# Transformer trunk with gated token mixing, dilated attention, MLPs, RMS norms

A Trainium2 kernel in Tile, and a series of changes to it. Each change is traced through the code, then its result is given.

The kernel keeps activations as eight feature tiles `h[k]` of 128 partitions by 1024 tokens and computes its large products with float32r matmuls on high and low parts, three per product. A gated mixing layer comes first, then MLP and attention stages whose weights and partial results pass through SBUF pools and DRAM tiles, and last a normalised store to `outT`. PSUM is divided into three `mm` banks for long products and five `at` banks for sums, transposes and attention. Tile places the semaphores and the slots, while the PE instructions keep the order in which the code traces them. The `Flow` object decides, by an estimated PE time, where generators such as `spatial` and `final` put their instructions between the main matmuls.

## The inputs

The reference program's inputs, by name, type and shape:

~~~text
x: float32 [1, 1024, 1024]
mix_norm_g: float32 [2, 1024]
mlp_norm_g: float32 [2, 1024]
final_norm_g: float32 [1024]
a_w_in: float32 [1, 1024, 2048]
a_ln_g: float32 [1, 1024]
a_ln_b: float32 [1, 1024]
a_w_s: float32 [1, 8, 128, 128]
a_b_s: float32 [1, 8, 128]
a_w_out: float32 [1, 1024, 1024]
b_w_qkv: float32 [1, 1024, 4608]
b_w_out: float32 [1, 512, 1024]
rel_bias: float32 [32, 24]
w_up: float32 [2, 1024, 4096]
w_down: float32 [2, 4096, 1024]
~~~

## The kernel

This version passes the check below. Parts that the changes do not touch are left out, as marked.

~~~python
from contextlib import ExitStack, nullcontext
from itertools import chain
import numpy as np
import concourse.bass as bass
import concourse.tile as tile
from concourse import mybir
from concourse._compat import with_exitstack
from concourse.masks import make_identity
F32 = mybir.dt.float32
F32R = mybir.dt.float32r
AF = mybir.ActivationFunctionType
ALU = mybir.AluOpType
PSUM = bass.MemoryType.PSUM
DRAM = bass.MemoryType.DRAM
P = 128
D = 1024
S = 1024
HALF = 512
KT = D // P
EPS = 1e-6
NEG = 1e30
BIG = 3.0e38
DIL = (1, 4, 16)
VEC = 384
def half(s):
    return slice(s * HALF, (s + 1) * HALF)
def blk(b, n=1):
    return slice(b * P, (b + n) * P)
class Event:
    def __init__(self):
        self.t = None
class Flow:
    def __init__(self):
        self.t, self.side = 0.0, []
    def add(self, gen, after=0.0):
        self.side.append([gen, (None, self.t + after)])
    def pe(self, ns):
        self.t += ns
    def ready(self, s):
        ev, at = s[1]
        if ev is None:
            return at
        return None if ev.t is None else ev.t + at
    def step(self, s):
        try:
            w = next(s[0])
            s[1] = (w[0], w[1]) if isinstance(w, tuple) else (None, self.t + w)
        except StopIteration:
            self.side.remove(s)
    def pump(self):
        while True:
            for s in self.side:
                at = self.ready(s)
                if at is not None and at <= self.t:
                    self.step(s)
                    break
            else:
                return
    def run(self, ns):
        self.t += ns
        self.pump()
    def until(self, there):
        while not there():
            at = [a for a in (self.ready(s) for s in self.side) if a is not None]
            self.t = max(self.t, min(at))
            self.pump()
    def drain(self):
        while self.side:
            at = [a for a in (self.ready(s) for s in self.side) if a is not None]
            self.t = max(self.t, min(at))
            self.pump()
ORDER = (1, 2, 0)
COL = 0.422
TRANSPOSE = 115.0
PRIO = 60
WARM = 11
MMB = 3
OPEN = 5
WHOLE = 6
FIRST = 6
LATER = (2, 4, 6)
CALM = (1600.0, 1600.0, 1200.0, 1600.0)
PREPARED = ((1, 2, 3, 4, 5, 6), (7,))
APART = 11
BESIDE = (8, 9, 10)
STEPS = (5, 3)
ROOTS = ((0, 7, 0, 1, 0), (1, 7, 0, 1, 2))
GATE, ROWS, RB = 6, 10000, 5
NARROW = 68
ASIDE = {768: (4,)}
EARLY = 4
PACE = (1700.0, 1800.0, 3000.0)
LAT = dict(sum=2600.0, rms=2600.0, tile=1600.0, gate=8500.0, soft=5500.0, turn=4200.0, fe=1300.0, v=2000.0, qk=4200.0, merge=2600.0, out=700.0, fex=3.0, ve=1600.0, vd=6000.0, ex=18000.0, ones=900.0)
@with_exitstack
def trunk(ctx: ExitStack, tc: tile.TileContext, xT, w_u, w_v, w_o, w_s, b_s, w_qkv, w_vt, w_bo, rel,
          w_up, w_dn, w_dl, vecs, onehot, outT):
    nc = tc.nc
    flow = Flow()
    const = ctx.enter_context(tc.tile_pool(name="const", bufs=1))
    slots = ctx.enter_context(tc.tile_pool(name="slots", bufs=37))
    wpool = ctx.enter_context(tc.tile_pool(name="wpool", bufs=8))
    tpool = ctx.enter_context(tc.tile_pool(name="tpool", bufs=13))
    small = ctx.enter_context(tc.tile_pool(name="small", bufs=3))
    psm = ctx.enter_context(tc.tile_pool(name="psm", bufs=MMB, space=PSUM))
    psa = ctx.enter_context(tc.tile_pool(name="psa", bufs=8 - MMB, space=PSUM))
    dram = ctx.enter_context(tc.tile_pool(name="dram", bufs=2, space=DRAM))
    ctx.enter_context(tc.manual_schedule(engines={mybir.EngineType.PE}))
    def temp():
        return tpool.tile([P, HALF], F32, tag="t", name="t")
    def spare():
        return tpool.tile([P, HALF], F32, tag="b", name="b", bufs=2)
    def rtemp():
        return tpool.tile([P, HALF], F32R, tag="t", name="tr")
    def slot(shape=(P, S), dtype=F32, name="s"):
        return slots.tile(list(shape), dtype, tag="s", name=name)
    class Pair:
        def __init__(self, t):
            self.t = t
            self.hi, self.lo = t if isinstance(t, tuple) else (t[:, 0, :], t[:, 1, :])
        def split(self, src, engine=None):
            n = src.shape[1]
            split(self.hi[:, 0:n], self.lo[:, 0:n], src, engine)
            return self
        def both(self):
            return self.hi, self.lo
    def pair(name="y"):
        return Pair(slot((P, 2, HALF), F32R, name))
    def wpair(name="wp"):
        return Pair(wpool.tile([P, 2, HALF], F32R, tag="w", name=name))
    def raw():
        return tpool.tile([P, HALF], F32, tag="r", name="r", bufs=4)
    def load(src, t=None):
        src, n = src if isinstance(src, list) else [src], 0
        t = raw() if t is None else t
        for x in src:
            nc.sync.dma_start(t[:, n:n + x.shape[1]], x)
            n += x.shape[1]
        return t[:, 0:n]
    def mm_bank():
        return psm.tile([P, HALF], F32, tag="mm", name="mm")
    def at_bank():
        return psa.tile([P, HALF], F32, tag="at", name="at")
    def matmul(out, lhsT, rhs, passes=1, **kw):
        nc.tensor.matmul(out, lhsT, rhs, **kw)
        n = 1
        for d in rhs.shape[1:]:
            n *= d
        flow.pe(max(n, 64) * COL * passes)
    def transpose(out, src):
        nc.tensor.transpose(out, src, ident)
        flow.pe(TRANSPOSE)
    vec = const.tile([P, 7, KT], F32, name="vec")
    nc.scalar.dma_start(vec, vecs)
    ident = const.tile([P, P], F32, name="ident")
    make_identity(nc, ident)
    ones = const.tile([P, P], F32, name="ones")
    nc.vector.memset(ones, 1.0)
    power = small.tile([P, 4], F32, name="power", bufs=1)
    nc.vector.memset(power, -0.5)
    warm = small.tile([P, 1], F32, name="warm", bufs=1)
    nc.scalar.activation(warm, power[:, 0:1], AF.Gelu)
    h = [slot(name="h") for k in range(KT)]
    idle = psa.tile([P, HALF], F32, tag="at", name="idle")
    for _ in range(WARM):
        nc.tensor.matmul(idle[:, 0:P], ones, ones, start=True, stop=True)
    def split(hi, lo, src, engine=None):
        return (nc.scalar.activation(hi, src, AF.Copy).ins,
                (engine or nc.vector).tensor_tensor(lo, src, hi.bitcast(F32), op=ALU.subtract).ins)
    def weight(src, own=None):
        lo = wpool.tile([P, D], F32R, tag="w", name="wlo")
        hi = wpool.tile([P, D], F32R, tag="w", name="whi")
        for i in range(2):
            split(hi[:, half(i)], lo[:, half(i)], load(src[:, half(i)], own and own()))
        return hi, lo
    def mm(bank, w, cols, x, ks=None):
        hi, lo = w
        n = len(cols)
        for k in range(n) if ks is None else ks:
            c = cols[k]
            flow.until(lambda: len(x) > k)
            matmul(bank, hi[:, c], x[k][0], start=(k == 0), stop=False)
            matmul(bank, hi[:, c], x[k][1], start=False, stop=False)
            matmul(bank, lo[:, c], x[k][0], start=False, stop=(k == n - 1))
            flow.pump()
    KCOLS = [blk(k) for k in range(KT)]
    roots = []
    def rsqrt(src, scale, out=None):
        n = src.shape[1]
        v = small.tile([P, n], F32, tag="rv", name="rv")
        nc.vector.tensor_scalar(v, src, scale, EPS, op0=ALU.mult, op1=ALU.add)
        q = small.tile([P, n], F32, tag="rq", name="rq") if out is None else out
        roots.append(nc.gpsimd.tensor_tensor(q, v, power[:, 0:n], op=ALU.pow).ins)
        return q
    class Square:
        def __init__(self, cols, first=(0,)):
            self.cols, self.acc, self.first, self.begun = cols, None, first, False
            self.n = cols.stop - cols.start
        def add(self, k):
            if k == KT - 1 and len(self.first) > 1:
                self.total()
            sq = temp()[:, 0:self.n]
            nc.scalar.activation(sq, h[k][:, self.cols], AF.Square)
            if k in self.first:
                self.acc = sq
                self.parts = [sq] if k == 0 else self.parts + [sq]
            elif k < KT - 1:
                nc.gpsimd.tensor_tensor(self.acc, self.acc, sq, op=ALU.add)
            elif self.n < HALF or len(self.first) > 1:
                self.parts.append(sq)
            else:
                nc.vector.tensor_tensor(self.acc, self.acc, sq, op=ALU.add)
        def total(self):
            x = self.parts.pop(0)
            last = not self.parts
            if not self.begun:
                self.ps = at_bank()
            for b in range(self.n // P):
                matmul(self.ps[:, b:b + 1], x[:, blk(b)], ones[:, 0:1], passes=2, start=not self.begun, stop=last,
                       skip_group_check=True)
                self.begun = True
        def sums(self):
            while len(self.parts) > 1:
                self.total()
                yield LAT["ones"] if self.n == HALF else 0
            self.total()
        def rms(self, out=None):
            with tc.high_priority(offset=PRIO):
                return rsqrt(self.ps[:, 0:self.n // P], 1.0 / D, out)
    def spread(r):
        pb = at_bank()
        for b in range(r.shape[1]):
            transpose(pb[:, blk(b)], r[:, b:b + 1].to_broadcast([P, P]))
        return pb
    def normed(sq, gi, out):
        yield from sq.sums()
        r = sq.rms()
        yield LAT["rms"]
        pb = spread(r)
        for k in range(KT):
            t = temp()
            nc.vector.scalar_tensor_tensor(t, h[k][:, sq.cols], vec[:, gi, k:k + 1], pb, op0=ALU.mult, op1=ALU.mult)
            hi, lo = pair().both()
            split(hi, lo, t)
            yield LAT["tile"]
            out.append((hi, lo))
    def start_norm(sq, gi):
        out = []
        flow.add(normed(sq, gi, out), LAT["sum"])
        return out
    def add_h(o, cols, ps):
        x = h[o][:, cols]
        nc.vector.tensor_tensor(x, x, ps, op=ALU.add)
    def both(w, cols, ys, out):
        for s in range(2):
            b = mm_bank()
            mm(b, w, cols, ys[s])
            out(s, b)
    SEVEN = (1, 5, 7, 6, 2, 3, 4)
    def three(bank, w, c, x, start, stop, own=slice(0, HALF), **kw):
        matmul(bank, w.hi[:, c], x.hi[:, own], start=start, stop=False, **kw)
        matmul(bank, w.hi[:, c], x.lo[:, own], start=False, stop=False, **kw)
        matmul(bank, w.lo[:, c], x.hi[:, own], start=False, stop=stop, **kw)
    def product(bank, w, xs, more=False):
        for k, x in enumerate(xs):
            three(bank, w, blk(k), x, not more and k == 0, k == len(xs) - 1, skip_group_check=True)
            flow.pump()
    class Weights:
        def __init__(self, src, own=None, place=None, order=(5, 6, 2, 7, 3)):
            self.own, self.place, self.order = own or raw, place or wpair, order
            self.w = {}
            self.r = {ij: load(src(*ij), self.own()) for ij in ((1, 0), (1, 1), (0, 0), (0, 1))}
        def __getitem__(self, p):
            return self.w[p]
        def split(self, p, src):
            self.w[p] = self.place().split(src)
# ... lines 276 to 290 left out
    def ahead(w):
        it = w.steps() if w else iter(())
        return lambda: next(it, None)
# ... lines 294 to 299 left out
    class Terms:
        def __init__(self):
            self.blocks = {(j, s): [] for j in range(2) for s in range(2)}
            self.t = {1: self.blocks[0, 0], 2: self.blocks[1, 0], 3: self.blocks[1, 1], 4: [], 5: [], 6: [], 7: []}
            self.kept = []
            self.there = [Event() for _ in range(4)]
        def first(self, sq, gi):
            yield from sq.sums()
            r = sq.rms()
            yield LAT["rms"]
            pb = spread(r)
            for k in range(KT):
# ... lines 312 to 319 left out
                self.blocks[k // 4, 0].append(x)
        def second(self, sq, gi):
            yield from sq.sums()
            r = sq.rms()
# ... lines 324 to 326 left out
            for k in range(4):
# ... lines 328 to 344 left out
                self.t[6].append(pair("t2").split(t2))
        def second_plain(self, sq, gi):
            yield from sq.sums()
            r = sq.rms()
# ... lines 349 to 376 left out
        def rest(self, n=3):
            for k, x in enumerate(self.kept):
                self.t[7].append(pair("t3").split(x[:, 0, :]))
                if k < n:
                    self.t[4].append(pair("t4").split(x[:, 1, :]))
        def last(self):
            t4 = temp()
            nc.gpsimd.tensor_copy(t4, self.kept[3][:, 1, :])
            return lambda: self.t[4].append(pair("t4").split(t4))
    def start_terms(sq, s, gi, terms):
        flow.add((terms.second if s else terms.first)(sq, gi), LAT["sum"])
    wd = {(i, p): dram.tile([P, 2, HALF], F32, name=f"wd{i}_{p}", bufs=1) for i in (*sum(PREPARED, BESIDE), APART) for p in SEVEN}
    def prepare(unit_list, pace):
        tt = nc.vector.tensor_tensor
        def raws(i):
            n = 3 * (i // 3 * 3 + ORDER[i % 3])
            return [load(w_qkv[n + a][:, half(b)], temp()) for a, b in ((0, 0), (1, 0), (1, 1), (0, 1))]
# ... lines 394 to 397 left out
            def put(p, src):
                hi, lo = rtemp(), rtemp()
                split(hi, lo, src)
                for e, t in enumerate((hi, lo)):
                    nc.sync.dma_start(wd[i, p][:, e, :], t.bitcast(F32))
# ... lines 403 to 419 left out
    LATE = {("dl", 0, a): w_dl[0, a] for a in range(4)}
# ... lines 421 to 423 left out
    LATE_DL = {("dl", 1, a): w_dl[1, a] for a in range(4)}
    wl = {key: dram.tile([P, 2, HALF], F32, name="wl" + "_".join(map(str, key)), bufs=1) for key in (*LATE, *LATE_DL)}
    def fetch(src):
        r = rtemp()
        return r, load(src, r.bitcast(F32))
    unsaved = []
    def save():
        for dst, t in unsaved:
            nc.sync.dma_start(dst, t.bitcast(F32))
        unsaved.clear()
    def placed(dst, held):
        lo, r = held
        hi = rtemp()
        split(hi, lo, r)
        unsaved.extend((dst[:, e, :], t) for e, t in enumerate((hi, lo)))
# ... lines 439 to 485 left out
    def late(*key, place=None):
        w = (place or wpair)()
        nc.sync.dma_start(w.t.bitcast(F32), wl[key])
        return w
    vg = {}
    wsh = slot((P, 8, P), F32R, "wsh")
    wsl = slot((P, 8, P), F32R, "wsl")
    rb = slot((P, 8, P), F32, "rb")
    rsb = slot(name="rsb")
    rs = const.tile([P, 8], F32, name="rs")
    ys = [[], []]
    sq = [Square(half(0)), Square(half(1))]
    def load_x(s, k):
        nc.sync.dma_start(h[k][:, half(s)], xT[k * P:(k + 1) * P, half(s)])
    begun = []
    def scaled(s, k):
        x, g = h[k][:, half(s)], vec[:, 0, k:k + 1]
        hi, lo = pair().both()
        if (s, k) == (0, 0):
            nc.vector.tensor_scalar(hi, x, g, None, op0=ALU.mult)
        else:
            begun.append(nc.scalar.activation(hi, x, AF.Copy, scale=g).ins)
        nc.vector.scalar_tensor_tensor(lo, x, g, hi.bitcast(F32), op0=ALU.mult, op1=ALU.subtract)
        ys[s].append((hi, lo))
        sq[s].add(k)
    def spread_rms(s):
        pb = spread(rs[:, 4 * s:4 * s + 4])
        nc.scalar.activation(rsb[:, half(s)], pb, AF.Copy)
        yield 0
    gate_raw, gate_split = [], []
    def gate_loads():
        for i in range(2):
            w3 = spare().rearrange("p (g t) -> p g t", g=4)
            nc.scalar.dma_start(w3, w_s[:, 4 * i:4 * i + 4, :])
            gate_raw.append(w3)
    def gate_weights():
        one = rtemp()[:, 0:P]
        nc.scalar.activation(one, ones, AF.Copy)
        for i, w3 in enumerate(gate_raw):
            nc.gpsimd.affine_select(w3, w3, pattern=[[0, 4], [1, P]], compare_op=ALU.is_ge, fill=0.0,
                                    base=0, channel_multiplier=-1)
            gate_split[:] = split(wsh[:, 4 * i:4 * i + 4, :], wsl[:, 4 * i:4 * i + 4, :], w3)
        yield ROWS
        for i in range(2):
            ps = at_bank()
            for e, w in enumerate((wsh, wsl)):
                matmul(ps, one, w[:, 4 * i:4 * i + 4, :], start=e == 0, stop=e == 1)
            for g in range(4):
                m = 4 * i + g
                nc.vector.scalar_tensor_tensor(rb[:, m, :], ps[:, blk(g)], vec[:, 6, m:m + 1], rb[:, m, :],
                                               op0=ALU.mult, op1=ALU.add)
            yield 1000
    v_done = [Event() for _ in range(8)]
    gated = [Event() for _ in range(8)]
    def spatial():
        for n in range(8):
            yield v_done[n], 600
            v = vg[n]
            st = small.tile([P, 2, 6], F32, tag="bn", name="bn")
            for i in range(2):
                nc.vector.bn_stats(st[:, i, :], v[:, i * HALF:(i + 1) * HALF])
            mv = small.tile([P, 2], F32, tag="mv", name="mv")
            nc.vector.bn_aggr(mv, st.rearrange("p a b -> p (a b)"))
            r = rsqrt(mv[:, 1:2], 1.0)
            parts = []
            for i in range(2):
                t, hi, lo = temp(), rtemp(), rtemp()
                c = slice(i * HALF, (i + 1) * HALF)
                nc.vector.tensor_scalar(t, v[:, c], mv[:, 0:1], r, op0=ALU.subtract, op1=ALU.mult)
                split(hi, lo, t)
                parts.append((hi, lo))
            yield LAT["gate"]
            for i in range(2):
                hi, lo = parts[i]
                ps = at_bank()
                for g in range(4):
                    o, m = ps[:, blk(g)], 4 * i + g
                    matmul(o, hi[:, blk(g)], wsh[:, m, :], start=True, stop=False)
                    matmul(o, hi[:, blk(g)], wsl[:, m, :], start=False, stop=False)
                    matmul(o, lo[:, blk(g)], wsh[:, m, :], start=False, stop=True)
                for g in range(4):
                    m = 4 * i + g
                    nc.vector.scalar_tensor_tensor(v[:, blk(m)], ps[:, blk(g)], vec[:, 5, m:m + 1], rb[:, m, :],
                                                   op0=ALU.mult, op1=ALU.add)
                yield 500
            gated[n].t = flow.t
    gelus = []
    def v_out(banks, chunks):
        for n in chunks:
            for f in range(2):
                if (n, f) in banks:
                    if n not in vg:
                        vg[n] = slot(name="vg")
                    gelus.append(nc.scalar.activation(vg[n][:, half(f)], banks.pop((n, f)), AF.Gelu,
                                                      scale=rs[:, n:n + 1]).ins)
            v_done[n].t = v_done[n].t or flow.t
    for gi, chunks in enumerate(((0, 1, 2), (3, 4, 5), (6, 7))):
        banks = {}
        for k in range(KT):
            if gi == 0:
                load_x(0, k)
                if k >= 5:
                    load_x(1, k - 5)
            if gi == 0:
                scaled(0, k)
            with tc.issue_after(roots[0] if k == 1 else gelus[5]) if gi == 1 and k else nullcontext():
                w = weight(w_v[k])
            if gi == 0:
                if k == 5:
                    with tc.issue_after(begun[1]):
                        gate_loads()
                if k == GATE:
                    gate = gate_weights()
                    flow.add(gate, next(gate))
                if k == 7:
                    with tc.issue_after(begun[RB]):
                        nc.scalar.dma_start(rb.rearrange("p m t -> p (m t)"), b_s.partition_broadcast(P))
                    with tc.issue_after(gate_split[0]), tc.issue_after(gate_split[1]):
                        for i in range(3):
                            scaled(1, i)
            if gi == 1:
                if k == 0:
                    flow.add(spatial())
                if k < 5:
                    load_x(1, k + 3)
                    scaled(1, k + 3)
            if k == 0:
                for i, n in enumerate(chunks):
                    for f in range(2):
                        banks[n, f] = mm_bank() if 2 * i + f >= 6 - MMB else at_bank()
            order = [(e, i, n, f) for i, n in enumerate(chunks) for f in range(2) for e in range(3)]
            if gi == 0 and k == 0:
                order.sort(key=lambda t: (t[0], t[3]))
            for e, i, n, f in order:
                x, c = ys[n // 4][k], blk(n % 4)
                matmul(banks[n, f], x[e == 1][:, c], w[e == 2][:, half(f)], start=(k == 0 and e == 0),
                       stop=(k == 7 and e == 2))
                if e == 2:
                    flow.pump()
                if (gi, k, i, f, e) in ROOTS:
                    for _ in sq[gi].sums():
                        pass
                    sq[gi].rms(rs[:, 4 * gi:4 * gi + 4])
                    flow.add(spread_rms(gi), 4000)
                if k == 7 and e == 2 and f == 1 and (i or gi == 2):
                    v_out(banks, chunks[:i + 1])
    def u_out(m, s, ps):
        t = temp()
        with tc.high_priority(offset=PRIO):
            nc.vector.tensor_tensor(t, ps, rsb[:, half(s)], op=ALU.mult)
        nc.scalar.activation(t, t, AF.Gelu)
        for b in range(4):
            x = vg[4 * s + b][:, blk(m)]
            nc.vector.tensor_tensor(x, x, t[:, blk(b)], op=ALU.mult)
    def u_split(s):
        out = []
        for m in range(8):
            hi, lo = pair().both()
            for b in range(4):
                split(hi[:, blk(b)], lo[:, blk(b)], vg[4 * s + b][:, blk(m)])
            out.append((hi, lo))
        return out
# ... lines 648 to 675 left out
    def hidden_tile(k, what):
        if (k, what) not in hidden:
            hidden[k, what] = dram.tile([P, HALF], F32, tag=f"hid{k}_{what}", name=f"hid{k}_{what}", bufs=1)
        return hidden[k, what]
    def kept(k, terms):
        for what, t in terms.items():
            nc.sync.dma_start(hidden_tile(k, what), t)
    def squared(t, src=None):
        nc.scalar.activation(t, t if src is None else src, AF.Relu)
        nc.scalar.activation(t, t, AF.Square)
    def hidden_terms(q, c11, c21, c12, c22, t2, store=True):
        t3 = spare()
        nc.vector.tensor_tensor(t3, c22, c12, op=ALU.subtract)
# ... lines 689 to 698 left out
        def up_weights(q):
            return Weights(lambda i, j: w_up[layer, q, i, j])
        tiles = [(q, i) for q in range(2) for i in range(2)]
        c = {}
        def held_terms(q):
            hidden_terms(q, c[q, 0, 0], c[q, 1, 0], c[q, 0, 1], c[q, 1, 1], c[q, 0, 0])
# ... lines 705 to 782 left out
            def more():
                forward()
                calls[0] += 1
                if q >= OPEN and calls[0] in LATER:
                    save()
                    next(coming_late[layer], None)
                if q == 15 and calls[0] == 7:
                    save()
# ... lines 791 to 842 left out
    class Down:
        def __init__(self, layer):
            self.layer = layer
            self.order = [14, *range(14)]
            self.x = {k: {} for k in self.order}
            self.u = {}
            self.todo = [(t % 4, range(max(0, t - 3), min(t, 14) + 1)) for t in range(18)]
            self.todo[13], self.todo[17] = (1, range(10, 13)), (1, range(13, 15))
# ... lines 851 to 860 left out
        def take(self, k, src, which):
            for p in which:
                self.x[k][p] = pair("hx").split(src[p])
# ... lines 864 to 870 left out
        def inputs(self, t, which):
            k = self.order[t] if t < 15 else 0
            if k:
                self.take(k, {p: load(hidden_tile(k, p), temp()) for p in which}, which)
        def run(self, w):
            for t, (a, ks) in enumerate(self.todo):
# ... lines 877 to 882 left out
                def xs(p):
                    return [self.x[self.order[k]][p] for k in ks]
                def add(i, s, src, engine=nc.vector):
                    return engine.tensor_tensor(hs[i, s], hs[i, s], src, op=ALU.add).ins
# ... lines 887 to 917 left out
                then(nc.vector.tensor_tensor(self.u[a], self.u[a], b, op=ALU.add).ins, 6)
                product(a_, w[2], xs(2), True)
                then(add(0, 0, a_), 2)
                product(d, w[3], xs(3), True)
                then(add(0, 1, d), 3)
                if t >= 14:
                    for i, s in ((1, 1), (0, 1)):
                        add(i, s, self.u[a], nc.gpsimd)
                product(e, w[4], xs(4), True)
                self.emptied = add(1, 0, e)
                then(self.emptied, 4)
                if t >= 14:
                    add(1, 0, self.u[a], nc.gpsimd)
                w = wn
        def ends(self, s):
            if s == 0:
                self.xe = {}
                self.we = [late("dl", self.layer, a, place=lambda: pair("we")) for a in range(4)]
            for j in range(2):
                self.xe[j, s] = pair("xe").split(load(hidden_tile(15, (j, s)), temp()))
        def close(self, last, stored=None):
            for cols, after in last:
                s, n = cols.start // HALF, cols.stop - cols.start
                own = slice(cols.start - s * HALF, cols.stop - s * HALF)
                sq = Square(cols) if n == HALF else Square(cols, (0, 5, 6))
                for o in range(8):
                    b = mm_bank()
                    for j in range(2):
                        three(b[:, 0:n], self.we[o % 4], blk(2 * (o // 4) + j), self.xe[j, s], j == 0, j == 1, own)
                        flow.pump()
                    add_h(o, cols, b[:, 0:n])
                    if stored:
                        nc.sync.dma_start(stored[o][s], h[o][:, cols])
                    sq.add(o)
                after(sq, self.emptied)
    tab = small.tile([33, 24], F32, name="tab", bufs=1)
    nc.vector.memset(tab[32:33, :], NEG)
    nc.scalar.dma_start(tab[0:32, :], rel)
    tabs = [small.tile([33, 24], F32R, name=f"tab{e}", bufs=1) for e in range(2)]
    split(*tabs, tab)
    bvec = dram.tile([8, 3, VEC], F32, name="bvec", bufs=1)
    def bias_rows():
        for g in range(3):
# ... lines 961 to 963 left out
            oh = rtemp()
            nc.scalar.activation(oh[0:33, 0:VEC], raw[0:33, 0:VEC], AF.Copy)
            yield 6000
            ps = at_bank()
            for e, t in enumerate(tabs):
                matmul(ps[0:8, 0:VEC], t[:, 8 * g:8 * g + 8], oh[0:33, 0:VEC], start=e == 0, stop=e == 1)
            bv = temp()
            nc.vector.tensor_copy(bv[0:8, 0:VEC], ps[0:8, 0:VEC])
            nc.sync.dma_start(bvec[:, g, :], bv[0:8, 0:VEC])
    def value_weights(r, place=None):
        return [late("vt", k) if ("vt", k) in LATE and r == 0 else (place or wpair)().split(load(w_vt[r, k]))
                for k in range(KT)]
# ... lines 976 to 978 left out
    hd = [[dram.tile([P, HALF], F32, name=f"hd{m}_{s}", bufs=1) for s in range(2)] for m in range(KT)]
# ... lines 980 to 1000 left out
    def bias_turn(rev, w):
        t = spare().rearrange("p (a b) -> p a b", a=2)
        src = rev[:, 0:2 * w]
        nc.vector.tensor_copy(t[:, :, 0:w], bass.AP(tensor=src.tensor, offset=src.offset + w - 1,
                                                    ap=[list(src.ap[0]), [w, 2], [-1, w]]))
        return t
    def permuted(t, s, g):
# ... lines 1008 to 1011 left out
        return t.rearrange("p (r q) -> p q r", r=d)[:, s * n:(s + 1) * n, :]
    def own(t, g):
        return t if g == 0 else t.rearrange("p (q r) -> p q r", r=DIL[g])
    units = [(hp, g) for hp in range(4) for g in ORDER]
    NU = len(units)
    class Unit:
        pass
    U = []
    for hp, g in units:
        u = Unit()
        u.hp, u.g = hp, g
        u.qk, u.scored, u.v, u.pv = Event(), Event(), Event(), Event()
        U.append(u)
    merged = {(hp, i): Event() for hp in range(4) for i in range(2)}
    rested = [Event() for hp in range(4)]
    valued = {(hp, i): Event() for hp in range(4) for i in range(2)}
    vd = [dram.tile([S, 4, 4, 64], F32, name=f"vd{r}", bufs=1) for r in range(3)]
    unit_w = [{} for _ in range(NU)]
    lead, vloads = [], {}
    AHEAD = 7
    def unit_weights():
        tt = nc.vector.tensor_tensor
        for i, w in enumerate(unit_w):
            if (i, 1) in wd:
                for p in (1, 5, 6, 2, 7, 3, 4):
                    t = wpool.tile([P, 2, HALF], F32R, tag="w", name="wp")
                    lead[:] = [nc.sync.dma_start(t.bitcast(F32), wd[i, p]).ins]
                    w[p] = Pair(t)
                    yield
# ... lines 1041 to 1043 left out
            def put(p, src):
                w[p] = wpair().split(src)
# ... lines 1046 to 1061 left out
    def more():
        if next(coming, 1) == 1:
            next(ending, None)
# ... lines 1065 to 1071 left out
    VSEQ = (1, 2, 5, 6, 7, 3, 4)
# ... lines 1073 to 1112 left out
        def added(x, bank):
            t = temp()
            nc.vector.tensor_tensor(t, x, bank, op=ALU.add)
            return t
# ... lines 1117 to 1177 left out
    def place(g, kb):
        return (kb % 2, kb // 2) if g == 1 else (kb // 4, kb % 4)
    def unit_qk(i):
# ... lines 1181 to 1189 left out
        def place_of(m, s):
            if m not in qk:
                qk[m] = [slot((P, S), F32R, f"{'qk'[m]}{e}") for e in range(2)]
            return [permuted(t, s, g) for t in qk[m]]
        def halves(m, s, src):
            hi, lo = place_of(m, s)
            sc = -0.125 if m == 0 else 1.0
            with tc.high_priority(offset=PRIO):
                nc.scalar.activation(hi, src, AF.Copy, scale=sc)
                nc.vector.scalar_tensor_tensor(lo, src, sc, hi.bitcast(F32), op0=ALU.mult, op1=ALU.subtract)
        def total(x0, x1, t=None):
            t = temp() if t is None else t
            with tc.high_priority(offset=PRIO):
                nc.vector.tensor_tensor(t, x0, x1, op=ALU.add)
            return t
        def copied(out, src):
            with tc.high_priority(offset=PRIO):
                nc.scalar.activation(out, src, AF.Copy)
            return out
        a = mm_bank()
        product(a, w[1], x[1])
        more()
        sums = copied(mm_bank(), a)
        d = mm_bank()
        product(d, w[5], x[5])
        more()
        k1 = copied(temp(), d)
        product(sums, w[6], x[6], True)
        more()
        q1 = copied(temp(), sums)
        product(a, w[2], x[2], True)
        more()
        halves(0, 0, own(a, g))
        product(sums, w[7], x[7], True)
        more()
        if i > 0:
            flow.until(lambda: U[i - 1].scored.t is not None)
        if i < NU - 1:
            U[i + 1].bias = bias_turn(*U[i + 1].rev)
        halves(1, 1, own(total(k1, sums, k1), g))
        product(d, w[3], x[3], True)
        more()
        halves(0, 1, own(total(q1, d, q1), g))
        product(sums, w[4], x[4], True)
        more()
        halves(1, 0, own(sums, g))
        u.q, u.k = qk[0], qk[1]
        u.qk.t = flow.t
# ... lines 1238 to 1246 left out
    def scores(u, j):
        keys, at, width = geometry(u.g, j)
        sb = [at_bank(), at_bank()]
        for i in range(2):
            kc = blk(*keys[i])
            c = slice(at[i], at[i] + keys[i][1] * P)
            for a, b in ((0, 0), (0, 1), (1, 0)):
# ... lines 1254 to 1270 left out
        return ps
    def turned(u, j, ps, last=False):
        _, _, width = geometry(u.g, j)
        out = []
# ... lines 1275 to 1313 left out
    calm = [0.0]
    def turn_for(after):
        while flow.t < calm[0]:
            yield calm[0] - flow.t
        calm[0] = flow.t + after
    def scorer():
        for n, (i, j) in enumerate(seq):
            u = U[i]
            if j == 0:
                yield u.qk, LAT["qk"]
                u.st = small.tile([P, 8, 2, 2], F32, tag=f"st{u.g}", name=f"st{u.g}", bufs=2)
# ... lines 1325 to 1364 left out
    def exchange(u):
        g = u.g
        sc = dram.tile([S, 4], F32, tag=f"sc{g}", name=f"sc{g}")
# ... lines 1368 to 1375 left out
        e = small.tile([P, 8, 2, 2], F32, tag=f"ex{g}", name=f"ex{g}", bufs=1)
# ... lines 1377 to 1381 left out
    def merge(hp, i):
# ... lines 1383 to 1389 left out
        mn = small.tile([P, 4, 2], F32, tag="mn", name="mn", bufs=2)
        nc.vector.tensor_tensor(mn, e[0][:, :, :, 0], e[1][:, :, :, 0], op=ALU.min)
        nc.vector.tensor_tensor(mn, mn, e[2][:, :, :, 0], op=ALU.min)
        f = small.tile([P, 3, 4, 2], F32, tag="f", name="f", bufs=2)
# ... lines 1394 to 1396 left out
        dn = small.tile([P, 4, 2], F32, tag="dn", name="dn", bufs=2)
        d2 = small.tile([P, 4, 2], F32, tag="d2", name="d2", bufs=2)
        nc.vector.tensor_tensor(dn, f[:, 0], e[0][:, :, :, 1], op=ALU.mult)
        for g in (1, 2):
            nc.vector.tensor_tensor(d2, f[:, g], e[g][:, :, :, 1], op=ALU.mult)
            nc.vector.tensor_tensor(dn, dn, d2, op=ALU.add)
        nc.vector.reciprocal(dn, dn)
        for g in range(3):
            nc.vector.tensor_tensor(f[:, g], f[:, g], dn, op=ALU.mult)
        quick.__exit__(None, None, None)
        yield LAT["merge"]
        def factors(g):
            fe = temp()
            with tc.high_priority(offset=PRIO):
                nc.scalar.activation(fe.rearrange("p (b a c) -> p b a c", b=4, a=2),
                                     f[:, g, :, :, None].to_broadcast([P, 4, 2, 64]), AF.Copy)
            return fe
        def spread_factors(fe):
            pb = at_bank()
            for b in range(4):
                transpose(pb[:, blk(b)], fe[:, blk(b)])
            return pb
        rest = None
        fe_ns = LAT["fe"] * (2.2 if hp == 3 else LAT["fex"])
        for g in (1, 2):
            fe = factors(g)
            if g == 2 and hp == 3:
                mine = factors(0)
            yield fe_ns
            if hp < 3:
                yield from turn_for(CALM[3])
            pb = spread_factors(fe)
            t = temp()
            with tc.issue_after(whole[hp, 0]) if hp == 3 and (hp, 0) in whole else nullcontext():
                nc.vector.tensor_tensor(own(t, g), permuted(us_[g].N, i, g), own(pb, g), op=ALU.mult)
            if rest is None:
                rest = t
            else:
# ... lines 1435 to 1442 left out
        N = us_[0].N[:, half(i)]
# ... lines 1444 to 1451 left out
    def split_N(hp, i):
        N = [u for u in U if u.hp == hp and u.g == 0][0].N[:, half(i)]
        if hp < 3:
            od = dram.tile([P, 2, HALF], F32, name=f"od{hp}_{i}", bufs=1)
# ... lines 1456 to 1463 left out
    def outs_load(hp, i):
        t = slot((P, 2, HALF), F32R, "o")
        nc.sync.dma_start(t.bitcast(F32), kept_outs[hp, i])
        outs[hp, i] = Pair(t)
    wbo = {}
    def proj_load(hp, b):
        wbo[hp, b] = late("bo", hp, b)
    def h_load(s, ms):
        for m in ms:
            if s == 0:
                h[m] = slot(name="h")
            nc.sync.dma_start(h[m][:, half(s)], hd[m][s])
# ... lines 1476 to 1478 left out
        def behind(load, *args):
            with tc.issue_after(vloads[NU - 2]):
                load(*args)
# ... lines 1482 to 1499 left out
        yield
        for hp in range(2):
            behind(outs_load, hp, 1)
        behind(h_load, 1, range(8))
        yield
    ending = end_loads()
    def project(i, hps, after=None, ms=range(KT)):
        held, ms = {}, list(ms)
        def begin(m):
            held[m] = mm_bank()
            if not after:
                nc.scalar.activation(held[m], h[m][:, half(i)], AF.Copy)
        def leave(m, b):
            nc.scalar.activation(h[m][:, half(i)], b, AF.Copy)
        left = None
        begin(ms[0])
        for n, m in enumerate(ms):
            b = held.pop(m)
            for hp in hps:
                three(b, wbo[hp, m // 4], blk(m % 4), outs[hp, i], bool(after) and hp == hps[0], hp == hps[-1],
                      skip_group_check=True)
                if hp == hps[0]:
                    if left:
                        leave(*left)
                        left = None
                    if n + 1 < len(ms):
                        begin(ms[n + 1])
                flow.pump()
            if after:
                add_h(m, half(i), b)
                after(m)
            else:
                left = m, b
            yield
        if left:
            leave(*left)
# ... lines 1536 to 1555 left out
    for _ in project(0, [3], sq[0].add, range(FIRST)):
        pass
    if FIRST < KT:
        for _ in project(0, range(4), sq[0].add, range(FIRST, KT)):
            pass
    start_terms(sq[0], 0, 3, terms)
# ... lines 1562 to 1567 left out
    for _ in project(1, [3], sq[1].add, range(WHOLE)):
        pass
    if WHOLE < KT:
        for _ in project(1, range(4), sq[1].add, range(WHOLE, KT)):
            pass
    start_terms(sq[1], 1, 3, terms)
    for q, i, j in order[6:]:
        first[q][i, j] = late("up", q, i, j)
    quarter = lambda i: slice(i * 256, (i + 1) * 256)
    def final(sq):
        yield from sq.sums()
        r = sq.rms()
        yield LAT["rms"]
        pb = spread(r)
        n = HALF // sq.n
        out = outT.rearrange("(k p) t -> p k t", p=P)
        aside = ASIDE.get(sq.cols.start, ())
        if aside:
            copied = temp()[:, 0:sq.n]
            nc.scalar.activation(copied, pb[:, 0:sq.n], AF.Copy)
        for k in range(0, KT, n):
            t = temp().rearrange("p (k t) -> p k t", k=n)
            for i in range(n):
                x, g = h[k + i][:, sq.cols], vec[:, 4, k + i:k + i + 1]
                if k in aside:
                    nc.scalar.activation(t[:, i, :], x, AF.Copy, scale=g)
                    nc.gpsimd.tensor_tensor(t[:, i, :], t[:, i, :], copied, op=ALU.mult)
                else:
                    nc.vector.scalar_tensor_tensor(t[:, i, :], x, g, pb[:, 0:sq.n], op0=ALU.mult, op1=ALU.mult)
            nc.sync.dma_start(out[:, k:k + n, sq.cols], t)
            yield LAT["out"]
    def finish(sq, emptied):
        flow.add(final(sq), LAT["sum"])
    mlp(1, terms, first, [(half(0), finish), (quarter(2), finish), (quarter(3), finish)])
    flow.drain()
def _bucket(d):
    n_buckets, exact, far = 32, 16, 2048
    nf = np.maximum(d, 1).astype(np.float32)
    large = exact + (np.log(nf / np.float32(exact)) / np.float32(np.log(far / exact))
                     * np.float32(n_buckets - exact)).astype(np.int32)
    return np.where(d < exact, d, np.minimum(large, n_buckets - 1))
# ... lines 1609 to 1616 left out
def _stationary(w):
    k, m = w.shape
    return np.ascontiguousarray(w.reshape(k // P, P, m // P, P).transpose(2, 1, 0, 3).reshape(m // P, P, k))
def kernel(**inputs):
# ... lines 1621 to 1650 left out
    for name, v in arrays.items():
        v = np.ascontiguousarray(v)
        maps[f"in_{name}"] = v
        args.append(nc.dram_tensor(f"in_{name}", v.shape, mybir.dt.from_np(v.dtype), kind="ExternalInput").ap())
    args.append(nc.dram_tensor("outT", (D, S), F32, kind="ExternalOutput").ap())
# ... lines 1656 to 1660 left out
~~~

## The check

Each version is built for the chip and then run in the instruction-level simulator with its race detector on. The run must end, and the outputs must be finite and agree with the reference within bounds. A version can fail by a data race (a PSUM bank conflict among them), a semaphore race, a deadlock, NaN or inf, wrong values, a read of memory that it has not written, or a refusal by the build. The simulator fills memory that was never written with NaN and refuses most reads of bytes that still belong to an earlier tile. Tile gives a tile its slot at its first write; tiles of one tag take their slots in the order in which the code first writes them, while other ready work may be reordered; a deadlock over slots is found when the kernel is built.

## Change 1, to the kernel above

~~~diff
--- before.py
+++ after.py
@@ -155,10 +155,10 @@
     make_identity(nc, ident)
     ones = const.tile([P, P], F32, name="ones")
     nc.vector.memset(ones, 1.0)
-    power = small.tile([P, 4], F32, name="power", bufs=1)
-    nc.vector.memset(power, -0.5)
-    warm = small.tile([P, 1], F32, name="warm", bufs=1)
-    nc.scalar.activation(warm, power[:, 0:1], AF.Gelu)
+    scalars = small.tile([P, 2], F32, name="scalars", bufs=1)
+    eps, warm = scalars[:, 0:1], scalars[:, 1:2]
+    nc.vector.memset(eps, EPS)
+    nc.scalar.activation(warm, eps, AF.Copy)
     h = [slot(name="h") for k in range(KT)]
     idle = psa.tile([P, HALF], F32, tag="at", name="idle")
     for _ in range(WARM):
@@ -186,20 +186,30 @@
     roots = []
     def rsqrt(src, scale, out=None):
         n = src.shape[1]
+        sd = small.tile([P, n], F32, tag="sd", name="sd")
+        roots.append(nc.scalar.activation(sd, src, AF.Sqrt, bias=eps, scale=scale).ins)
         v = small.tile([P, n], F32, tag="rv", name="rv")
         nc.vector.tensor_scalar(v, src, scale, EPS, op0=ALU.mult, op1=ALU.add)
+        r = small.tile([P, n], F32, tag="rr", name="rr")
+        nc.vector.reciprocal(r, sd)
+        a = small.tile([P, n], F32, tag="ra", name="ra")
+        nc.vector.tensor_tensor(a, r, v, op=ALU.mult)
+        nc.vector.scalar_tensor_tensor(a, a, -0.5, r, op0=ALU.mult, op1=ALU.mult)
         q = small.tile([P, n], F32, tag="rq", name="rq") if out is None else out
-        roots.append(nc.gpsimd.tensor_tensor(q, v, power[:, 0:n], op=ALU.pow).ins)
+        nc.vector.scalar_tensor_tensor(q, a, 1.5, r, op0=ALU.add, op1=ALU.mult)
         return q
     class Square:
         def __init__(self, cols, first=(0,)):
             self.cols, self.acc, self.first, self.begun = cols, None, first, False
             self.n = cols.stop - cols.start
+            self.x = [None] * KT
+        def tile(self, k):
+            return h[k][:, self.cols] if self.x[k] is None else self.x[k]
         def add(self, k):
             if k == KT - 1 and len(self.first) > 1:
                 self.total()
             sq = temp()[:, 0:self.n]
-            nc.scalar.activation(sq, h[k][:, self.cols], AF.Square)
+            nc.scalar.activation(sq, self.tile(k), AF.Square)
             if k in self.first:
                 self.acc = sq
                 self.parts = [sq] if k == 0 else self.parts + [sq]
@@ -940,12 +950,24 @@
                 s, n = cols.start // HALF, cols.stop - cols.start
                 own = slice(cols.start - s * HALF, cols.stop - s * HALF)
                 sq = Square(cols) if n == HALF else Square(cols, (0, 5, 6))
+                hold = n < HALF and cols.stop == S
+                def begin(o):
+                    b = mm_bank() if o < 6 else at_bank()
+                    for i in range(2):
+                        sq.x[o + i] = b[:, i * n:(i + 1) * n]
+                        nc.scalar.activation(sq.x[o + i], h[o + i][:, cols], AF.Copy)
+                if hold:
+                    begin(0)
                 for o in range(8):
-                    b = mm_bank()
+                    b = sq.x[o] if hold else mm_bank()[:, 0:n]
+                    if hold and o % 2 == 0 and o < 6:
+                        begin(o + 2)
                     for j in range(2):
-                        three(b[:, 0:n], self.we[o % 4], blk(2 * (o // 4) + j), self.xe[j, s], j == 0, j == 1, own)
+                        three(b, self.we[o % 4], blk(2 * (o // 4) + j), self.xe[j, s], j == 0 and not hold, j == 1, own,
+                              skip_group_check=hold)
                         flow.pump()
-                    add_h(o, cols, b[:, 0:n])
+                    if not hold:
+                        add_h(o, cols, b)
                     if stored:
                         nc.sync.dma_start(stored[o][s], h[o][:, cols])
                     sq.add(o)
@@ -1584,16 +1606,18 @@
         aside = ASIDE.get(sq.cols.start, ())
         if aside:
             copied = temp()[:, 0:sq.n]
-            nc.scalar.activation(copied, pb[:, 0:sq.n], AF.Copy)
+            with tc.high_priority(offset=PRIO):
+                nc.scalar.activation(copied, pb[:, 0:sq.n], AF.Copy)
         for k in range(0, KT, n):
             t = temp().rearrange("p (k t) -> p k t", k=n)
             for i in range(n):
-                x, g = h[k + i][:, sq.cols], vec[:, 4, k + i:k + i + 1]
+                x, g = sq.tile(k + i), vec[:, 4, k + i:k + i + 1]
                 if k in aside:
                     nc.scalar.activation(t[:, i, :], x, AF.Copy, scale=g)
                     nc.gpsimd.tensor_tensor(t[:, i, :], t[:, i, :], copied, op=ALU.mult)
                 else:
-                    nc.vector.scalar_tensor_tensor(t[:, i, :], x, g, pb[:, 0:sq.n], op0=ALU.mult, op1=ALU.mult)
+                    nc.vector.scalar_tensor_tensor(t[:, i, :], x, g, pb[:, 0:sq.n] if sq.x[0] is None else copied,
+                                                   op0=ALU.mult, op1=ALU.mult)
             nc.sync.dma_start(out[:, k:k + n, sq.cols], t)
             yield LAT["out"]
     def finish(sq, emptied):
~~~

The change computes `rsqrt` with a ScalarE square root and a VectorE correction, and keeps the last quarter's sums in PSUM, where matmuls add onto copied `h`. Two things are to be checked: whether the written-bits are set on every column `begin` fills before `three` accumulates there, and whether every later reader of those columns takes `sq.tile` instead of `h`.

`close` runs `quarter(2)` just before `quarter(3)`. Its eight groups each write `b[:, 0:n]` of an `mm_bank()`, `n` being 256, and start with `start=True`. The Trainium skill's page on PSUM states that such a matmul clears the bits of the whole 2 KiB bank; only written columns are set again. Each group leaves columns 256 to 511 clear. `final` takes only `at_bank()` tiles, so these are the last `mm` users before `quarter(3)`. In `quarter(3)`, `begin(0)`, `begin(2)` and `begin(4)` hold all three `mm` slots until `final`, so at least one bank has a clear upper half. `begin` fills it by ScalarE, which by the same page sets no bits. `j == 0 and not hold` is false, so the odd tile's first matmul finds clear bits and overwrites the copied `h`.

`Square.add` reads `self.tile(k)` and `final` reads `sq.tile(k + i)`, with `copied` in place of `pb`. Both readers do take the PSUM columns. They square and normalise an odd tile that holds the product alone, so tokens 768 to 1023 lose the residual there and get a wrong norm.

Verdict: it gives wrong values.

Result: the version gave wrong values.

~~~text
output 0 (1, 1024, 1024): relative error 3.216e-01 (under 2e-2 is asked for); farthest at (0, 1015, 503): 0.1662300080060959 for -4.474081993103027
~~~

## Change 2, to the kernel above

~~~diff
--- before.py
+++ after.py
@@ -155,10 +155,10 @@
     make_identity(nc, ident)
     ones = const.tile([P, P], F32, name="ones")
     nc.vector.memset(ones, 1.0)
-    power = small.tile([P, 4], F32, name="power", bufs=1)
-    nc.vector.memset(power, -0.5)
-    warm = small.tile([P, 1], F32, name="warm", bufs=1)
-    nc.scalar.activation(warm, power[:, 0:1], AF.Gelu)
+    scalars = small.tile([P, 2], F32, name="scalars", bufs=1)
+    eps, warm = scalars[:, 0:1], scalars[:, 1:2]
+    nc.vector.memset(eps, EPS)
+    nc.scalar.activation(warm, eps, AF.Copy)
     h = [slot(name="h") for k in range(KT)]
     idle = psa.tile([P, HALF], F32, tag="at", name="idle")
     for _ in range(WARM):
@@ -186,15 +186,25 @@
     roots = []
     def rsqrt(src, scale, out=None):
         n = src.shape[1]
+        sd = small.tile([P, n], F32, tag="sd", name="sd")
+        roots.append(nc.scalar.activation(sd, src, AF.Sqrt, bias=eps, scale=scale).ins)
         v = small.tile([P, n], F32, tag="rv", name="rv")
         nc.vector.tensor_scalar(v, src, scale, EPS, op0=ALU.mult, op1=ALU.add)
+        r = small.tile([P, n], F32, tag="rr", name="rr")
+        nc.vector.reciprocal(r, sd)
+        a = small.tile([P, n], F32, tag="ra", name="ra")
+        nc.vector.tensor_tensor(a, r, v, op=ALU.mult)
+        nc.vector.scalar_tensor_tensor(a, a, -0.5, r, op0=ALU.mult, op1=ALU.mult)
         q = small.tile([P, n], F32, tag="rq", name="rq") if out is None else out
-        roots.append(nc.gpsimd.tensor_tensor(q, v, power[:, 0:n], op=ALU.pow).ins)
+        nc.vector.scalar_tensor_tensor(q, a, 1.5, r, op0=ALU.add, op1=ALU.mult)
         return q
     class Square:
         def __init__(self, cols, first=(0,)):
             self.cols, self.acc, self.first, self.begun = cols, None, first, False
             self.n = cols.stop - cols.start
+            self.x = [None] * KT
+        def tile(self, k):
+            return h[k][:, self.cols] if self.x[k] is None else self.x[k]
         def add(self, k):
             if k == KT - 1 and len(self.first) > 1:
                 self.total()
~~~

The change replaces the GPSIMD power in `rsqrt` with a ScalarE square root, a reciprocal and a correction step, and gives `Square` a list `x` and a method `tile`. Two things are to be checked: whether the chain through `sd`, `r` and `a` leaves the inverse root in `q`, and whether the ScalarE work that `issue_after(roots[0])` orders can always proceed.

`sd` is the root of src·scale + `eps`, and `nc.vector.memset(eps, EPS)` fills `eps`; `v` holds the same sum without the root. `r` is 1/`sd`. `a` becomes r·v, then −0.5·v·r², and `q` becomes (a + 1.5)·r, which is r·(1.5 − 0.5·v·r²): one Newton step towards the inverse root of `v`. `sd`, `r` and `a` have their own tags in `small`, three slots each, and are read only inside this chain, so no later reader holds them. `q` carries the inverse root.

The first `rsqrt` call is `sq[0].rms` at `(0, 7, 0, 1, 0)`, so `roots[0]` is a ScalarE square root traced while `gi` is 0. At `gi` 1, `k` 1, the block traces `weight(w_v[k])`, and its two `AF.Copy` writes of `hi` go behind that root. The root waits for four PE matmuls into `ps`, which finds a slot because `gi` 0's banks hold three of the five `at` slots. PE keeps traced order, and the `gi` 0 matmuls in front read `gi` 0's `w` and `ys[0]`, and the four themselves read `acc` and `ones`, never the later `hi`. No circle closes, and the copies proceed.

Verdict: it passes the check.

Result: the version passed the check.

## Change 3, on top of change 2

~~~diff
--- before.py
+++ after.py
@@ -85,7 +85,7 @@
 BESIDE = (8, 9, 10)
 STEPS = (5, 3)
 ROOTS = ((0, 7, 0, 1, 0), (1, 7, 0, 1, 2))
-GATE, ROWS, RB = 6, 10000, 5
+GATE, ROWS, RB, SPREAD = 6, 10000, 5, 10000
 NARROW = 68
 ASIDE = {768: (4,)}
 EARLY = 4
@@ -158,7 +158,9 @@
     scalars = small.tile([P, 2], F32, name="scalars", bufs=1)
     eps, warm = scalars[:, 0:1], scalars[:, 1:2]
     nc.vector.memset(eps, EPS)
-    nc.scalar.activation(warm, eps, AF.Copy)
+    power = small.tile([P, 4], F32, name="power", bufs=1)
+    nc.vector.memset(power, -0.5)
+    nc.scalar.activation(warm, eps, AF.Gelu)
     h = [slot(name="h") for k in range(KT)]
     idle = psa.tile([P, HALF], F32, tag="at", name="idle")
     for _ in range(WARM):
@@ -184,10 +186,16 @@
             flow.pump()
     KCOLS = [blk(k) for k in range(KT)]
     roots = []
-    def rsqrt(src, scale, out=None):
+    def rsqrt(src, scale, out=None, power_of=True):
         n = src.shape[1]
+        if power_of:
+            v = small.tile([P, n], F32, tag="rv", name="rv")
+            nc.vector.tensor_scalar(v, src, scale, EPS, op0=ALU.mult, op1=ALU.add)
+            q = small.tile([P, n], F32, tag="rq", name="rq") if out is None else out
+            roots.append(nc.gpsimd.tensor_tensor(q, v, power[:, 0:n], op=ALU.pow).ins)
+            return q
         sd = small.tile([P, n], F32, tag="sd", name="sd")
-        roots.append(nc.scalar.activation(sd, src, AF.Sqrt, bias=eps, scale=scale).ins)
+        nc.scalar.activation(sd, src, AF.Sqrt, bias=eps, scale=scale)
         v = small.tile([P, n], F32, tag="rv", name="rv")
         nc.vector.tensor_scalar(v, src, scale, EPS, op0=ALU.mult, op1=ALU.add)
         r = small.tile([P, n], F32, tag="rr", name="rr")
@@ -209,7 +217,7 @@
             if k == KT - 1 and len(self.first) > 1:
                 self.total()
             sq = temp()[:, 0:self.n]
-            nc.scalar.activation(sq, h[k][:, self.cols], AF.Square)
+            nc.scalar.activation(sq, self.tile(k), AF.Square)
             if k in self.first:
                 self.acc = sq
                 self.parts = [sq] if k == 0 else self.parts + [sq]
@@ -950,12 +958,24 @@
                 s, n = cols.start // HALF, cols.stop - cols.start
                 own = slice(cols.start - s * HALF, cols.stop - s * HALF)
                 sq = Square(cols) if n == HALF else Square(cols, (0, 5, 6))
+                hold = n < HALF and cols.stop == S
+                def begin(o):
+                    b = mm_bank() if o < 6 else at_bank()
+                    for i in range(2):
+                        sq.x[o + i] = b[:, i * n:(i + 1) * n]
+                        nc.scalar.activation(sq.x[o + i], h[o + i][:, cols], AF.Copy)
+                if hold:
+                    begin(0)
                 for o in range(8):
-                    b = mm_bank()
+                    b = sq.x[o] if hold else mm_bank()[:, 0:n]
+                    if hold and o % 2 == 0 and o < 6:
+                        begin(o + 2)
                     for j in range(2):
-                        three(b[:, 0:n], self.we[o % 4], blk(2 * (o // 4) + j), self.xe[j, s], j == 0, j == 1, own)
+                        three(b, self.we[o % 4], blk(2 * (o // 4) + j), self.xe[j, s], j == 0 and not hold, j == 1, own,
+                              skip_group_check=hold)
                         flow.pump()
-                    add_h(o, cols, b[:, 0:n])
+                    if not hold:
+                        add_h(o, cols, b)
                     if stored:
                         nc.sync.dma_start(stored[o][s], h[o][:, cols])
                     sq.add(o)
@@ -1594,16 +1614,18 @@
         aside = ASIDE.get(sq.cols.start, ())
         if aside:
             copied = temp()[:, 0:sq.n]
-            nc.scalar.activation(copied, pb[:, 0:sq.n], AF.Copy)
+            with tc.high_priority(offset=PRIO):
+                nc.scalar.activation(copied, pb[:, 0:sq.n], AF.Copy)
         for k in range(0, KT, n):
             t = temp().rearrange("p (k t) -> p k t", k=n)
             for i in range(n):
-                x, g = h[k + i][:, sq.cols], vec[:, 4, k + i:k + i + 1]
+                x, g = sq.tile(k + i), vec[:, 4, k + i:k + i + 1]
                 if k in aside:
                     nc.scalar.activation(t[:, i, :], x, AF.Copy, scale=g)
                     nc.gpsimd.tensor_tensor(t[:, i, :], t[:, i, :], copied, op=ALU.mult)
                 else:
-                    nc.vector.scalar_tensor_tensor(t[:, i, :], x, g, pb[:, 0:sq.n], op0=ALU.mult, op1=ALU.mult)
+                    nc.vector.scalar_tensor_tensor(t[:, i, :], x, g, pb[:, 0:sq.n] if sq.x[0] is None else copied,
+                                                   op0=ALU.mult, op1=ALU.mult)
             nc.sync.dma_start(out[:, k:k + n, sq.cols], t)
             yield LAT["out"]
     def finish(sq, emptied):
~~~

The change makes the GPSIMD power the default in `rsqrt` again and accumulates the last quarter's output in PSUM banks preloaded from `h`. Two things are to be checked: whether the banks held in `sq.x` get slots without blocking a later `mm_bank` or `at_bank` tile, and whether both halves of each bank have their written-bits set when `three` first adds to them.

`psm` has three slots and `psa` five. `begin(0)`, `begin(2)` and `begin(4)` take the three `mm` slots, which `quarter(2)` gives back through `add_h`; `begin(6)` takes one `at` slot. With `hold` true, `mm_bank()[:, 0:n]` is not evaluated, and each `Square` with its `final` takes only `at` tiles: one for `ps`, one for `pb`. Those of `half(0)` and `quarter(2)` are free again once VectorE has read them, and the bank of `begin(6)` holds one slot. Nothing blocks.

The eight groups of `quarter(2)` each wrote 256 columns with `start=True`. By the Trainium skill's page on PSUM this clears the bits of all 512 columns of the bank and sets only the 256 written. The held banks fill all three `mm` slots at once, so at least one inherits a clear upper half. The copies in `begin` run on ScalarE, and only TensorE changes these bits. `three` gets `j == 0 and not hold`, which is false. The lower half adds onto `h`; the upper half's first matmul overwrites it. `sq.tile` of that odd tile then holds the product without `h`, and both the sum of squares and the output for tokens 768 to 1023 are wrong.

Verdict: it gives wrong values.

Result: the version gave wrong values.

~~~text
output 0 (1, 1024, 1024): relative error 3.216e-01 (under 2e-2 is asked for); farthest at (0, 1015, 503): 0.16623005270957947 for -4.474081993103027
~~~

## Change 4, on top of change 2

~~~diff
--- before.py
+++ after.py
@@ -85,7 +85,7 @@
 BESIDE = (8, 9, 10)
 STEPS = (5, 3)
 ROOTS = ((0, 7, 0, 1, 0), (1, 7, 0, 1, 2))
-GATE, ROWS, RB = 6, 10000, 5
+GATE, ROWS, RB, SPREAD = 6, 10000, 5, 10000
 NARROW = 68
 ASIDE = {768: (4,)}
 EARLY = 4
@@ -158,7 +158,9 @@
     scalars = small.tile([P, 2], F32, name="scalars", bufs=1)
     eps, warm = scalars[:, 0:1], scalars[:, 1:2]
     nc.vector.memset(eps, EPS)
-    nc.scalar.activation(warm, eps, AF.Copy)
+    power = small.tile([P, 4], F32, name="power", bufs=1)
+    nc.vector.memset(power, -0.5)
+    nc.scalar.activation(warm, eps, AF.Gelu)
     h = [slot(name="h") for k in range(KT)]
     idle = psa.tile([P, HALF], F32, tag="at", name="idle")
     for _ in range(WARM):
@@ -184,10 +186,16 @@
             flow.pump()
     KCOLS = [blk(k) for k in range(KT)]
     roots = []
-    def rsqrt(src, scale, out=None):
+    def rsqrt(src, scale, out=None, power_of=True):
         n = src.shape[1]
+        if power_of:
+            v = small.tile([P, n], F32, tag="rv", name="rv")
+            nc.vector.tensor_scalar(v, src, scale, EPS, op0=ALU.mult, op1=ALU.add)
+            q = small.tile([P, n], F32, tag="rq", name="rq") if out is None else out
+            roots.append(nc.gpsimd.tensor_tensor(q, v, power[:, 0:n], op=ALU.pow).ins)
+            return q
         sd = small.tile([P, n], F32, tag="sd", name="sd")
-        roots.append(nc.scalar.activation(sd, src, AF.Sqrt, bias=eps, scale=scale).ins)
+        nc.scalar.activation(sd, src, AF.Sqrt, bias=eps, scale=scale)
         v = small.tile([P, n], F32, tag="rv", name="rv")
         nc.vector.tensor_scalar(v, src, scale, EPS, op0=ALU.mult, op1=ALU.add)
         r = small.tile([P, n], F32, tag="rr", name="rr")
@@ -202,9 +210,6 @@
         def __init__(self, cols, first=(0,)):
             self.cols, self.acc, self.first, self.begun = cols, None, first, False
             self.n = cols.stop - cols.start
-            self.x = [None] * KT
-        def tile(self, k):
-            return h[k][:, self.cols] if self.x[k] is None else self.x[k]
         def add(self, k):
             if k == KT - 1 and len(self.first) > 1:
                 self.total()
@@ -233,9 +238,9 @@
                 self.total()
                 yield LAT["ones"] if self.n == HALF else 0
             self.total()
-        def rms(self, out=None):
+        def rms(self, out=None, power_of=False):
             with tc.high_priority(offset=PRIO):
-                return rsqrt(self.ps[:, 0:self.n // P], 1.0 / D, out)
+                return rsqrt(self.ps[:, 0:self.n // P], 1.0 / D, out, power_of)
     def spread(r):
         pb = at_bank()
         for b in range(r.shape[1]):
@@ -1586,7 +1591,7 @@
     quarter = lambda i: slice(i * 256, (i + 1) * 256)
     def final(sq):
         yield from sq.sums()
-        r = sq.rms()
+        r = sq.rms(None, True)
         yield LAT["rms"]
         pb = spread(r)
         n = HALF // sq.n
~~~

The change gives `rsqrt` both methods, with the square root as default in `rms` and the power elsewhere and in `final`, and removes `x` and `tile` from `Square`. Two things are to be checked: whether `roots` holds an entry when `issue_after(roots[0])` is traced, and whether no remaining code reads `x` or `tile` of a `Square`.

`roots.append` now stands only in the `power_of` branch, and `sq[0].rms` in `gi` 0 passes False, so it adds nothing. The next caller is `spatial`, added at `gi` 1, `k` 0; its `rsqrt(mv[:, 1:2], 1.0)` uses the default True. It waits for `v_done[0]` plus 600 ns. `v_out` sets that event in `gi` 0 at `k` 7, `i` 1, after which six matmuls remain, at 512 × 0.422, or 216 ns, each. Three more precede the first `flow.pump()` of `gi` 1, so 1944 ns have passed, and this pump steps `spatial` through its `rsqrt`. At `k` 1 `roots[0]` exists. It is a GPSIMD instruction, and `weight` traces only on sync, ScalarE and VectorE, so the block gets no edge that could hold it.

`Square.add` reads `h[k][:, self.cols]`, and `final` reads `h[k + i][:, sq.cols]`. The `Square` of the kernel printed above has neither `x` nor `tile`, and the left-out lines are ones the changes do not touch. No reader of the removed names exists.

Verdict: it passes the check.

Result: the version passed the check.
